# A change to a kernel

A Trainium2 kernel in raw Bass. Each change is traced through the code before it is run; then its result is given, and at the end why.

## The inputs

From the reference program:

~~~python
D_MODEL = 1024
BATCH = 1
SEQ = 256
DEPTH = 2
MEM_LEN = 256
HEAD_DIM = 64
ROPE_THETA = 10000.0
NORM_EPS = 1e-6
BLOCK = 128
SWA_HEADS = 8
SWA_KV_HEADS = 2
SWA_WINDOW = 128
MLA_HEADS = 8
MLA_Q_RANK = 384
MLA_KV_RANK = 256
MLA_NOPE_DIM = 64
MLA_ROPE_DIM = 32
MLA_V_DIM = 64
A_Q = SWA_HEADS * HEAD_DIM
A_KV = SWA_KV_HEADS * HEAD_DIM
EVEN_IN = A_Q + 2 * A_KV + MLA_Q_RANK + MLA_KV_RANK + MLA_ROPE_DIM
EVEN_SPLITS = [A_Q, A_Q + A_KV, A_Q + 2 * A_KV, A_Q + 2 * A_KV + MLA_Q_RANK,
               A_Q + 2 * A_KV + MLA_Q_RANK + MLA_KV_RANK]
EVEN_OUT = SWA_HEADS * HEAD_DIM + MLA_HEADS * MLA_V_DIM
DIL_HEADS = D_MODEL // HEAD_DIM
DIL_PATTERNS = ((128, 1), (512, 4), (2048, 16))
X_HEADS = 4
X_HEAD_DIM = 128
FFN_HIDDEN = -(-8 * D_MODEL // (3 * 256)) * 256
GRID_W = 64
CTX_LEN = 256
EPS = 1e-6
POOL_WINDOWS = (2, 4, 8, 16)
POOL_GROUPS = 4
POOL_GROUP_DIM = D_MODEL // 16
POOL_WIDTH = POOL_GROUPS * POOL_GROUP_DIM
SGU_CHUNK = 128
SGU_HEADS = 4
NA_KH = 8
def setup_inputs(seed=0):
    out = dict(first_inputs(seed))
    for name, value in second_inputs(seed + 1).items():
        if name != "x":
            out[name + "_2"] = value
    return out
def setup_inputs(seed=0):
    import zlib
    import numpy as np
    out = dict(_drawn_inputs(seed))
    spreads = {}
    factors = {'l0_mix_norm': 8.0,
     'l0_sinks': 7.463,
     'l0_q_norm': 8.0,
     'l0_kv_norm': 8.0,
     'l0_x_norm': 8.0,
     'l0_mem_norm': 8.0,
     'l0_ffn_norm': 6.231,
     'l1_mix_norm': 8.0,
     'l1_x_norm': 8.0,
     'l1_mem_norm': 8.0,
     'l1_ffn_norm': 6.571,
     'ctx_2': 21.48,
     'pool_scale_2': 2.708,
     'na_rpb_2': 7.528,
     'c_ctx_2': 8.0}
    for name, (base, spread) in spreads.items():
        noise = np.random.default_rng([zlib.crc32(name.encode()), seed]).standard_normal(out[name].shape)
        drawn = base * np.exp(spread * noise) if base else spread * noise
        out[name] = jnp.asarray(drawn.astype(out[name].dtype))
    for name, factor in factors.items():
        out[name] = (out[name] * factor).astype(out[name].dtype)
    return out
~~~

## The kernel

This version passes the check below. Parts that the changes do not touch are left out, as marked.

~~~python
from contextlib import ExitStack
import numpy as np
import concourse.bass as bass
from concourse import mybir
F32 = mybir.dt.float32
F32R = mybir.dt.float32r
I32 = mybir.dt.int32
ACT = mybir.ActivationFunctionType
ALU = mybir.AluOpType
AX = mybir.AxisListType
P = 128
D = 1024
KD = D // P
S = 256
# ... lines 15 to 20 left out
BANK = 512
SLOT = 2048
RING, PIECE, NFULL = 2 * SLOT, 1024, 8
# ... lines 24 to 47 left out
def constants():
# ... lines 49 to 88 left out
    spread = np.zeros((P, 4, P))
# ... lines 90 to 113 left out
def build(nc, A, out):
    vcol = vec_columns()
    ctx = ExitStack()
    with ctx:
        def sb(name, shape, dt=F32):
            return ctx.enter_context(nc.sbuf_tensor(name, shape, dt))
        def sem(name):
            return ctx.enter_context(nc.semaphore(name))
# ... lines 122 to 124 left out
        RAW = sb("raw", [P, RING])
# ... lines 126 to 131 left out
        ROPE = sb("rope", [P, 4, S])
        SM = sb("scores", [P, 4, BANK])
        RSTD = sb("rstd", [P, 2 * S])
        PT = sb("probs_t", [P, 2, 2, BANK])
        VEC = sb("vec", [P, 256])
        MODC = sb("mod", [P, 96, 2])
        MGAIN = sb("mgain", [P, 2, KD, 2])
        SILC = sb("silc", [P, KD, 32])
# ... lines 140 to 143 left out
        PSACC = [ctx.enter_context(nc.psum_tensor(f"acc{i}", [P, BANK], F32)) for i in range(4)]
        PSS = [ctx.enter_context(nc.psum_tensor(f"pss{i}", [P, BANK], F32)) for i in range(2)]
        PST = ctx.enter_context(nc.psum_tensor("pst", [P, BANK], F32))
        PSO = ctx.enter_context(nc.psum_tensor("pso", [P, BANK], F32))
# ... lines 148 to 155 left out
        ident, ones = const("ident"), const("ones")
        row_of_two = [bass.AP(tensor=ident.tensor, offset=ident.offset + e, ap=[[ident.ap[0][0], 2], [0, 64]])
                      for e in range(2)]
        def view(t, base, shape, p0=0, p1=P):
            n = 1
            for x in t.shape[1:]:
                n *= x
            dims, step = [], 1
            for k in reversed(shape):
                dims.insert(0, [step, k])
                step *= k
            assert base + step <= n
            return bass.AP(tensor=t[:].tensor, offset=p0 * n + base, ap=[[n, p1 - p0]] + dims)
        TMP = view(PT, 2 * BANK, (2, BANK))
        def wk(base, *shape, **kw):
            return view(WK, base, shape, **kw)
# ... lines 172 to 217 left out
        u_t = lambda T: wk(1024, 2, T)
        vs = wk(2048, 4, S)
        pool_a = wk(3072, NB, 4, S)
        po = wk(5120, 2, 2 * S)
        y_t = lambda T: wk(0, KD, T)
# ... lines 223 to 228 stand in the diff
        sgu_t = view(MASK, 0, (4, P))
        raw_sgu = view(MASK, 512, (4, P))
        wpool = view(MASK, 1024, (2, P))
# ... lines 232 to 237 left out
        order = []
        def kp(w):
            return w.rearrange("(k p) n -> p k n", p=P)
        def part(src, base, n, at=0):
            return (base, n, at, src)
        def unit(*parts, words=SLOT, split=True):
            order.append((split, words, parts))
        def full(w, cols=256):
# ... lines 246 to 258 stand in the diff
            n = FFN2 // P * T // 2048
# ... lines 260 to 296 left out
        for l in range(2):
# ... lines 298 to 305 left out
            for b, (name, kt) in enumerate(BR):
                for m in range(0, D, P):
                    unit(part(w[:, :, 2304 + b * D + m:2304 + b * D + m + P], 0, P),
                         part(kp(A[name][l])[:, :, m:m + P], 8 * P, P), words=(8 + kt) * P)
            full(A["w_o_2"][l])
            tiles = 2048 // T
            for kind, c in ffn2_turns(T):
                if kind == "in":
# ... lines 314 to 329 stand in the diff
        for i, u in enumerate(order):
            if u[0]:
                if i + 1 in ahead:
                    landing.append(i + 1)
# ... lines 334 to 338 left out
        def cut(u):
# ... lines 340 to 343 left out
            for base, parts in regions.items():
                n, kt = parts[0][0], parts[0][2].shape[1]
# ... lines 346 to 351 left out
        pieces, raw_at, landed, after, arrivals = {}, {}, {}, {}, []
# ... lines 353 to 429 left out
        w_full = [sem(f"w_full{i}") for i in range(NFULL)]
# ... lines 431 to 435 left out
        cols_free = sem("cols_free")
# ... lines 437 to 461 left out
        bn_done = sem("bn_done")
# ... lines 463 to 468 stand in the diff
        pad_zero = sem("pad_zero")
# ... lines 470 to 474 left out
        split_free = {}
# ... lines 476 to 481 stand in the diff
            per = BANK // T
# ... lines 483 to 518 left out
            turns[KD - 1] = list(range(min(n, KD - 2), KD))
            return turns
# ... lines 521 to 527 stand in the diff
                fence(pe, st)
            def take(kt, n, base=0):
                s = st["split"]
                assert order[st["unit"]][0]
                st["unit"] += 1
# ... lines 533 to 556 left out
            def arriving(groups, ready):
                kt = len(groups[0][0][1])
# ... lines 559 to 604 left out
            def turned(w, cols, src, kt, T, M=P, ready=None):
                wh, wl = w
                def group(m):
                    return lambda b: [
                        (b[0:M, T * j:T * j + T],
                         [((wh[:, k, cols[i]:cols[i] + M], wl[:, k, cols[i]:cols[i] + M]),
                           (src.high[:, k, 0:T], src.low[:, k, 0:T])) for k in range(kt)])
                        for j, i in enumerate(m)]
                groups_of([group(m) for m in banks(len(cols), T)], ready)
# ... lines 614 to 632 left out
            def modulate(accs, cols):
                u, q = st["unit"], st["freed"]
                assert not order[u][0]
                st["unit"] += 1
                if q % 2 and st["pair"] < q // 2:
                    columns()
                if q % 2 == 0:
                    pair_bank[q // 2], cols_bank[q // 2] = accs[q // 2 % 2], cols
                if q > 1 and q % 2 == 0 and accs[0] is accs[1]:
                    pe.wait_ge(rows_copied, q // 2)
                c, rows = 256 * (q % 2), KD // len(pieces[u])
                for k in range(KD):
                    r, n = 32 * (k % 4), k // rows
                    if k % rows == 0:
                        pe.wait_ge(w_full[landed[u, n][0]], landed[u, n][1])
                    at = raw_at[u, n] + 256 * (k % rows)
                    ins = mm(pair_bank[q // 2][r:r + 32, c:c + 256], SILC[:, k, :], RAW[:, at:at + 256],
                             start=k < 4, stop=k >= 4)
                ins.then_inc(w_free, 1)
                st["freed"] += 1
                for n in range(len(pieces[u])):
                    raw_free[u, n] = (w_free, st["freed"])
            def columns():
                p = st["pair"]
                st["pair"] += 1
                pe.wait_ge(rows_copied, p + 1)
                if p:
                    pe.wait_ge(cols_free, p)
# ... lines 661 to 666 stand in the diff
            def mean_square(sq, nt, T):
# ... lines 668 to 675 left out
            def spread(T, at=0, dst=PST, to=None, column=False):
# ... lines 677 to 679 left out
                pe.wait_ge(root_done, st["spread"])
# ... lines 681 to 702 left out
            def attention(tasks, mods=0, lead=None, tail=None, keys=None, ropes=None, late=None):
# ... lines 704 to 748 left out
                cols, rows, spare = (PSACC[(st["acc"] + i) % 4] for i in (1, 2, 3))
                out_banks[first] = [PSO, spare, rows, PSS[0]] if pairs == 2 else [PSO, spare]
                turn_banks[first] = [PST] if mods else [PST, cols]
                part = None
                for j in range(pairs + 2):
                    if 0 < j <= pairs:
                        turn(2 * j - 2)
                    if j + 1 < pairs:
# ... lines 757 to 759 left out
                        if j + 1 == late:
                            pe.wait_ge(rope_done, st["rope"])
# ... lines 762 to 767 left out
                    if j == pairs + 1 and tail is not None:
                        part = tail(stores)
# ... lines 770 to 780 left out
            def heads_product(stores):
                w, b = grid(take(KD, 256), KD, 256), bank()
                def part(lo, hi):
                    for k in range(lo, hi):
                        need(stores + k + 1)
                        for j in range(2):
                            c = slice(P * j, P * j + P)
                            dst, x = b[:, S * j:S * j + S], (ot.high[:, k, :], ot.low[:, k, :])
                            mm(dst, w[0][:, k, c], x[0], start=k == 0 and j == 0, stop=False)
                            mm(dst, w[0][:, k, c], x[1], start=False, stop=False)
                            ins = mm(dst, w[1][:, k, c], x[0], start=False, stop=k == KD - 1 and j == 1)
                    return ins
                def rest():
                    part(3, KD).then_inc(acc_full, 1)
# ... lines 795 to 817 left out
            def last_product(src, step):
                x, far = src.tokens(0, S), src.tokens(S, 2 * S)
                four = [P * j for j in range(4)]
                wa, a = grid(take(4, 512), 4, 512), st["split"] - 1
                turned(wa, four, x, 4, S)
# ... lines 823 to 829 stand in the diff
                for j in range(2):
                    c = slice(P * (2 + j), P * (3 + j))
                    ins = product(acc[:, S * j:S * j + S],
                                  [((wa[0][:, k, c], wa[1][:, k, c]), (far.high[:, k, :], far.low[:, k, :]))
                                   for k in range(4)])
                    if j == 0:
# ... lines 836 to 842 stand in the diff
                st["store"] += KD
# ... lines 844 to 861 left out
            nc.tensor.transpose(b[:, 128:244], raw_vec[0:116, 1, :], ident[0:116, 0:116]).then_inc(acc_full, 1)
            mean_square(sq_x, KD, S)
            spread(S)
            for l in range(2):
# ... lines 866 to 944 left out
                pe.wait_ge(cols_free, st["pair"])
# ... lines 946 to 983 left out
            for l in range(2):
                T = 2 * S if l == 0 else S
                blocks = list(range(T // P))
                if l == 0:
# ... lines 988 to 991 left out
                    wb, bb = grid(take(KD, 256), KD, 256), st["split"] - 1
# ... lines 993 to 1002 left out
                    straight(wb, 256, at_pair, KD, [0, 1])
                    split_free[bb] = (acc_full, st["acc"])
# ... lines 1005 to 1010 stand in the diff
                for h in range(4):
                    ins = nc.tensor.transpose(b[:, P * h:P * h + P], raw_sgu[:, h, :], ident)
# ... lines 1013 to 1071 left out
                pe.wait_ge(cols_free, st["pair"])
# ... lines 1073 to 1095 left out
                if l == 0:
                    tables_free.append(st["split"] + 8)
# ... lines 1098 to 1104 stand in the diff
                            if l:
                                side_by_side(1, at_pair, ready=ready)
# ... lines 1107 to 1112 left out
                    else:
                        need(done[c])
                        cols = SLOT // tiles
                        last = l == 1 and (kind, c) == ffn2_turns(T)[-1]
                        if l == 0 and (kind, c) == ffn2_turns(T)[-1]:
                            last_product(hidden(c, T), step)
                            continue
                        for m in range(D // cols):
                            if l:
# ... lines 1122 to 1136 stand in the diff
            st = {"phase": 0, "rot": 0, "task": 0, "acc": 0}
            go = lambda: fence(pool, st)
            nc.gpsimd.memset(EPSC[:], EPS).then_inc(pad_zero, 1)
            nc.gpsimd.memset(SILC[:], 0.0).then_inc(pad_zero, 1)
            def skew():
# ... lines 1142 to 1144 left out
                for l in range(2):
                    pool.dma_start(lines[:, l, 48:79],
                                   A["na_rpb_2"][l].rearrange("h r c -> (h r) c")).then_inc(skew_w, 16)
# ... lines 1148 to 1153 left out
            def rope(raw, cosv, name):
                for g, r in zip(rotated[name], raw):
                    pool.wait_ge(acc_full, g + 1)
                    nc.gpsimd.tensor_tensor(r, r, cosv(r), ALU.mult).then_inc(rot_done, 1)
                    st["rot"] += 1
                    pool.wait_ge(rot_done, st["rot"])
            def attention(tasks, lead=None):
                slots, first = prob_slots(tasks), st["task"]
                for n, t in enumerate(tasks):
# ... lines 1163 to 1166 left out
                    nc.gpsimd.tensor_scalar(p, p, STAT[:, n % len(slots), 6:7], None, ALU.mult).then_inc(p_done, 1)
                st["task"] += len(tasks)
            def bias(l):
# ... lines 1170 to 1179 left out
                for i in range(NB * NA_H):
                    pool.wait_ge(w_low, split_pieces[bias_split[l] + i])
                    row = BIAS[:, i // NA_H, i % NA_H, :]
                    nc.gpsimd.tensor_tensor(row, row, win, ALU.add).then_inc(bias_done, 1)
# ... lines 1184 to 1192 left out
            for l in range(2):
# ... lines 1194 to 1197 left out
                rope(na_raw(2 * S if l == 0 else S), cos_axial, f"na{l}")
                attention(na_tasks(l))
# ... lines 1200 to 1206 stand in the diff
                    (first_in, A["vec_a"], raw_vec[0:117, 0, :]), (first_in, A["vec_b"], raw_vec[0:116, 1, :]),
                    (first_in, A["consts"][:, P:NFIRST], CST[:, P:NFIRST]),
                    (const_in, bass.AP(tensor=A["positions"].tensor, offset=0, ap=[[0, P], [1, S]]),
                     SM[:, 2, 0:S].bitcast(I32)),
                    (const_in, A["consts"][:, NFIRST:NCONST], CST[:, NFIRST:NCONST])):
# ... lines 1212 to 1217 left out
            def split_piece(s, n):
                u = split_ids[s]
                w0, nw, _ = pieces[u][n]
                act.wait_ge(w_full[landed[u, n][0]], landed[u, n][1])
                r = raw_at[u, n]
                nc.scalar.activation(WH[:, s % NSPLIT, w0:w0 + nw], RAW[:, r:r + nw], ACT.Copy).then_inc(w_high, 1)
            def split(n=1):
                for _ in range(n):
                    s = st["split"]
                    if s >= len(split_ids):
                        return
                    st["split"] += 1
                    u = split_ids[s]
                    if s >= NSPLIT:
                        act.wait_ge(*split_free[s - NSPLIT])
                    for n in range(len(pieces[u])):
                        split_piece(s, n)
            def copy_out(dst, src=lambda b: b[:, 0:BANK], scale=1.0):
                b, free = bank()
                nc.scalar.activation(dst, src(b), ACT.Copy, scale=scale).then_inc(free, 1)
# ... lines 1238 to 1266 left out
            def gained_highs(units, gain, n=4):
                nc.scalar.activation(SCRATCH[:, st["roots"] % 11:st["roots"] % 11 + 1], EPSC[:], ACT.Sqrt)
                st["roots"] += 1
                for u in range(units):
                    if u < units - 1:
                        split()
                    for i in range(n * u // units, n * (u + 1) // units):
# ... lines 1274 to 1276 left out
                        for k in tiles:
                            st["store"] += 1
                            nc.scalar.activation(at_pair.high[:, k, 0:S], XC[:, k, 0:S], ACT.Copy,
                                                 scale=VEC[:, gain + k:gain + k + 1]).then_inc(high_done, 1)
# ... lines 1281 to 1290 left out
            def highs(dsts, ready=None):
                for d in dsts:
# ... lines 1293 to 1299 left out
                    nc.scalar.activation(d.high, tmp_like(i, d.high), ACT.Copy).then_inc(high_done, 1)
# ... lines 1301 to 1317 left out
            def attention(tasks, mods=0, lead=None):
# ... lines 1319 to 1334 left out
                def probs(n):
# ... lines 1336 to 1341 left out
                    nc.scalar.activation(PT[:, j % 2, n % 2, 0:w], b[:, 0:w], ACT.Copy).then_inc(t_copied, 1)
# ... lines 1343 to 1363 left out
            def merged_high(T, k):
                st["store"] += 1
# ... lines 1366 to 1371 stand in the diff
                    st["pair"] += 1
                    act.wait_ge(w_free, 2 * p + 2)
                    nc.scalar.activation(RSTD[:], pair_bank[p][:], ACT.Copy).then_inc(rows_copied, 1)
# ... lines 1375 to 1383 left out
            nc.scalar.activation(VEC[:, 128:244], b[:, 128:244], ACT.Copy).then_inc(free, 1)
# ... lines 1385 to 1390 left out
            for l in range(2):
                if l == 0:
# ... lines 1393 to 1400 left out
                    nc.scalar.activation(ROOTED, VEC[:, f:f + KD], ACT.Square).then_inc(gain_done, 1)
# ... lines 1402 to 1410 left out
                    nc.scalar.activation(kr[:, 0, :], b[64:96, S:2 * S], ACT.Copy).then_inc(free, 1)
# ... lines 1412 to 1423 left out
                    nc.scalar.activation(ROPE[:], ROPE[:], ACT.Sin).then_inc(sin_done, 1)
# ... lines 1425 to 1539 left out
            for l in range(2):
# ... lines 1541 to 1608 left out
                residual_squares(4, sq2 if T == 2 * S else sq1, T)
                root(KD, T)
# ... lines 1611 to 1623 stand in the diff
                                    nc.scalar.activation(SM[:, st["sig"] % 2, S * j:S * j + S], b[:, S:2 * S],
# ... lines 1625 to 1630 stand in the diff
                                if m or c or n[0]:
                                    act.wait_ge(stored, st["store"])
                                nc.scalar.activation(SM[:, i % 2, :], b[:], ACT.Relu).then_inc(relu_done, 1)
                                st["sig"] += 1
                                highs([hidden(c, T).tiles(m + n[0], m + n[-1] + 1)],
# ... lines 1636 to 1644 stand in the diff
                            st["roots"] += 1
                            for u in range(4):
# ... lines 1647 to 1653 left out
                            nc.scalar.activation(RCOL, RCOL, ACT.Sqrt, scale=1.0 / D, bias=EPSC[:]).then_inc(fin_root, 1)
                            act.wait_ge(fin_root, 3)
                            for j in range(2):
                                y = out_nat[:, 1, BANK * j:BANK * j + BANK]
                                nc.scalar.activation(y, y, ACT.Copy, scale=RCOL[:, 1:2]).then_inc(fin_out, 1)
                                act.wait_ge(fin_out, j + 1)
                                act.dma_start(out[0, P:2 * P, BANK * j:BANK * j + BANK], y).then_inc(out_sem, 16)
# ... lines 1661 to 1669 stand in the diff
                            st["acc"] = g + 1
# ... lines 1671 to 1676 left out
                            half_squares(1, g, 0)
# ... lines 1678 to 1696 stand in the diff
            BIG = 3.0e38
# ... lines 1698 to 1717 left out
            def split(n=1):
                for _ in range(n):
                    s = st["split"]
                    if s >= len(split_ids):
                        return
                    st["split"] += 1
                    for n in range(len(pieces[split_ids[s]])):
                        split_piece(s, n)
# ... lines 1726 to 1749 left out
            def inverted(T, at=0):
# ... lines 1751 to 1754 left out
                V.reciprocal(RSTD[:, at:at + w], RSTD[:, at:at + w]).then_inc(root_done, 1)
            def spreaded():
                st["spread"] += 1
                dve.wait_ge(spread_done, st["spread"])
# ... lines 1759 to 1792 left out
            def plain_norm(src, dst, gain=None, at=0):
                rstd(S, at)
                for k in range(KD):
                    if gain is None:
                        ins = V.tensor_tensor(dst[:, k, :], src[:, k, 0:S], PST[:, at:at + S], ALU.mult)
                    else:
                        ins = V.scalar_tensor_tensor(dst[:, k, :], src[:, k, 0:S], VEC[:, gain + k:gain + k + 1],
                                                     PST[:, at:at + S], ALU.mult, ALU.mult)
                link(ins)
# ... lines 1802 to 1808 stand in the diff
                for d in dsts:
# ... lines 1810 to 1837 left out
            def times_row(dst, g, scale=1.0):
                dve.wait_ge(acc_full, g + 1)
                V.scalar_tensor_tensor(dst, PSACC[g % 4][:].rearrange("p (a n) -> p a n", a=2), scale, RROW2, ALU.mult,
                                       ALU.mult).then_inc(acc_free[g % 4], 1)
# ... lines 1842 to 1858 left out
            def modulation(upto):
                while st["mod"] < upto:
                    p = st["mod"]
                    st["mod"] += 1
                    dve.wait_ge(cols_full, p + 1)
                    bm = vcol["b_mod_2"] + 4 * p
                    bias = VEC[:, bm:bm + 4]
                    new = MODC[:, 4 * p:4 * p + 4, :]
                    parts = cols_bank[p][:].rearrange("p (c g r) -> p c r g", c=4, r=32)[:, :, 0:2, :]
                    V.tensor_reduce(new, parts, AX.X, ALU.add).then_inc(cols_free, 1)
# ... lines 1869 to 1874 stand in the diff
                dve.wait_ge(rope_done, st["turned"])
            def key_turned():
                b, free = bank()
                V.tensor_tensor(kr_turned[:, 0, :], b[64:96, 0:S], sin_mla(kr)[:, 0, :], ALU.mult).then_inc(free, 1)
# ... lines 1879 to 1884 left out
            def rope(raw, sinv):
                dve.wait_ge(stored, st["store"])
                for i, r in enumerate(raw):
# ... lines 1888 to 1892 left out
                    V.tensor_tensor(tmp, rot, sinv(r), ALU.mult).then_inc(free, 1)
# ... lines 1894 to 1897 left out
            def final_tiles(u):
# ... lines 1899 to 1901 left out
                for t in (1, 0):
# ... lines 1903 to 1905 left out
                    V.tensor_tensor(out_nat[:, t, c], OUT_T[t][u // 2][:, S * (u % 2):S * (u % 2) + S], out_gain[:, c],
                                    ALU.mult).then_inc(fin_y, 1)
# ... lines 1908 to 1943 left out
            def attention(tasks, mods=0, lead=None, both=False, between=()):
# ... lines 1945 to 1970 left out
                def inverse(n):
# ... lines 1972 to 1979 left out
                    if both:
                        p = slots[n % len(slots)][:, 0:S]
                        V.tensor_scalar(p, p, stat[:, 6:7], None, ALU.mult).then_inc(p_done, 1)
                    p, c = slots[n % len(slots)][:, S:2 * S], 5 + t["nq"]
                    V.tensor_scalar(p, p, stat[:, c:c + 1], None, ALU.mult).then_inc(p_done_dve, 1)
# ... lines 1985 to 2020 left out
            def angle(i):
# ... lines 2022 to 2036 left out
                if i == 3:
                    V.tensor_copy(STAT[:, 0, 0:1], ROPE[:, 0, 0:1]).then_inc(angles, 1)
            for k in range(KD):
                g = st["acc"] + k // 2
                dve.wait_ge(acc_free[g % 4], g // 4 + 1)
                V.tensor_tensor(sq_x[:, k, :], XC[:, k, 0:S], XC[:, k, 0:S], ALU.mult).then_inc(sq_done, 1)
            st["acc"] += 5
            for l in range(2):
# ... lines 2045 to 2127 left out
                for kind, c in ffn_turns:
                    tiles = FFN_CHUNKS[c][1]
                    if kind == "in":
                        for m in range(0, tiles, 2):
# ... lines 2132 to 2146 left out
                            V.tensor_tensor(TMP[:, i % 2, :].rearrange("p (a n) -> p a n", a=2), gate,
                                            b[:].rearrange("p (a n) -> p a n", a=2), ALU.mult).then_inc(free, 1)
# ... lines 2149 to 2178 left out
            for l in range(2):
                T = 2 * S if l == 0 else S
                if l == 0:
# ... lines 2182 to 2185 left out
                    st["acc"] += 3
# ... lines 2187 to 2192 stand in the diff
                nb = T // P
# ... lines 2194 to 2198 left out
                for b in range(nb):
                    V.tensor_scalar(vs[:, b, :], vs[:, b, :], BN[:, b, 6:7], BN[:, b, 8:9], ALU.subtract,
                                    ALU.mult).then_inc(ln_done, 1)
# ... lines 2202 to 2215 left out
                for s in range(T // S):
# ... lines 2217 to 2220 left out
                    V.tensor_scalar(t[:, 1, :], b[:, S:2 * S], VEC[:, ps + 1:ps + 2], None, ALU.mult).then_inc(free, 1)
# ... lines 2222 to 2225 left out
                for s in range(T // S):
# ... lines 2227 to 2229 left out
                    V.tensor_tensor(TMP[:, i % 2, :].rearrange("p (a n) -> p a n", a=2),
                                    b[:, 0:BANK].rearrange("p (a n) -> p a n", a=2),
                                    u_t(T)[:, :, c], ALU.mult).then_inc(free, 1)
# ... lines 2233 to 2246 left out
                for b3 in range(3):
                    for m in range(KD):
# ... lines 2249 to 2260 left out
                        V.tensor_tensor(tmp if b3 else y, SM[:, i % 2, 0:T], b[:, 0:T], ALU.mult).then_inc(free, 1)
# ... lines 2262 to 2280 left out
                        split()
# ... lines 2282 to 2297 stand in the diff
                                st["sig"] += 1
                                for j in range(2):
                                    b, free = bank()
                                    st["relu"] += 1
                                    dve.wait_ge(relu_done, st["relu"])
                                    half = s[:, S * j:S * j + S]
                                    V.tensor_tensor(half, half, b[:, 0:S], ALU.add).then_inc(free, 1)
# ... lines 2305 to 2309 left out
                            for n in banks(2, T) if l == 0 else ():
                                b, free = bank()
                                st["relu"] += 1
                                dve.wait_ge(relu_done, st["relu"])
                                i = room()
# ... lines 2315 to 2320 stand in the diff
                    else:
                        if l == 0 and (kind, c) == ffn2_turns(T)[-1]:
                            mod_gain(1, 0)
                        nu = D * tiles // SLOT
                        nbk = 8 * T // BANK
                        last = l == 1 and (kind, c) == ffn2_turns(T)[-1]
                        if l == 0 and (kind, c) == ffn2_turns(T)[-1]:
# ... lines 2328 to 2336 stand in the diff
                            mod_tiles(1, 0, singles[0:2], S, hold=True)
                            residual_half(2, 48 * l + 40, 1)
                            mod_tiles(1, 0, singles[2:3], S, k=2, hold=True)
                            split()
# ... lines 2341 to 2346 stand in the diff
                            for m in banks(8, T)[i * nbk // nu:(i + 1) * nbk // nu]:
                                if l:
# ... lines 2349 to 2362 stand in the diff
            V.reciprocal(RCOL, RCOL).then_inc(fin_root, 1)
            dve.wait_ge(fin_root, 3)
            for j in range(2):
# ... lines 2366 to 2368 left out
                V.tensor_scalar(y, y, RCOL[:, 0:1], None, ALU.mult).then_inc(fin_half, 1)
            assert st["split"] == len(split_ids)
        @block.sync
        def _(sp):
            def rows(name):
                return A[name][0].rearrange("(b p) d -> p b d", p=P)
            def small_tables(l):
                sp.wait_ge(w_low, split_pieces[tables_free[l]])
                sp.wait_ge(pad_zero, 4 + l)
                sp.dma_start(raw_sgu, A["sgu_w_2"][l].rearrange("h p q -> p h q")).then_inc(sgu_in, 16)
                for g in range(4):
                    lo = 64 * (g % 2)
                    sp.dma_start(wpool[lo:lo + 64, g // 2, lo:lo + 64], A["w_pool_2"][l, g]).then_inc(b2_in, 16)
                sp.dma_start(sgu_b.rearrange("e (i p) -> e i p", i=2),
                             A["sgu_b_2"][l].rearrange("(i e) p -> e i p", e=2)).then_inc(b2_in, 16)
                sp.dma_start(pool_a, A["pool_m"].rearrange("p (b g t) -> p b g t", b=NB, g=4)).then_inc(b2_in, 16)
            sp.dma_start(nat[0], rows("x")).then_inc(x_in, 16)
            for at, i in enumerate(landing):
# ... lines 2387 to 2389 left out
                if at == NSPLIT:
                    sp.dma_start(nat[1], rows("mem")).then_inc(mem_in, 16)
                    sp.dma_start(nat[2], rows("ctx_2")).then_inc(ctx_in, 16)
                    sp.dma_start(MASK[:], A["masks"]).then_inc(masks_in, 16)
# ... lines 2394 to 2435 left out
~~~

## The check

Each version is built for the chip and then run in the instruction-level simulator with its race detector on. The run must end, and the outputs must be finite and agree with the reference within bounds. A version can fail by a data race, a semaphore race, a deadlock, NaN or inf, wrong values, a read of memory that it has not written, or a refusal by the build. The simulator fills memory that was never written with NaN and refuses most reads of bytes that still belong to an earlier tile.

## Change 1, to the kernel above

~~~diff
--- before.py
+++ after.py
@@ -223,6 +223,10 @@
         out_nat, out_gain = wk(0, NB, D), wk(2048, D)
         OUT_T = ((PSS[0], PSO), (PSS[1], PST))
         lines = wk(0, 2, 127, p1=120)
+        def vectors(q):
+            return 2 if q < 2 else 1
+        def mod_sum(q, s):
+            return wk(D * q, D) if s else (view(ROPE, 0, (D,)) if q % 2 == 0 else wk(2 * D, D))
         sgu_b = PT[0:2, 0, 0, 0:S]
         sgu_rows = bass.AP(tensor=sgu_b.tensor, offset=sgu_b.offset,
                            ap=[list(sgu_b.ap[0]), [P, 2], [0, NB], [1, P]])
@@ -246,13 +250,21 @@
             kt = w.shape[0] // P
             for c in range(0, w.shape[1], cols):
                 unit(part(kp(w)[:, :, c:c + cols], 0, cols), words=kt * cols)
-        mod_units = [(l, c) for l in range(2) for c in range(0, 6 * D, 256)]
+        mod_units = [(0, c) for c in range(0, 6 * D, 256)]
         mod_used, ahead = [], []
         def modulation(n):
             for l, c in mod_units[len(mod_used):len(mod_used) + n]:
                 unit(part(kp(A["w_mod_2"][l])[:, :, c:c + 256], 0, 256), split=False)
                 mod_used.append(1)
         MODS = 8
+        late_mods = []
+        def late_modulation():
+            q, j = (len(late_mods) // 8, len(late_mods) % 8) if len(late_mods) < 16 else \
+                (2 + (len(late_mods) - 16) // 4, 2 * ((len(late_mods) - 16) % 4))
+            n = 1 if q < 2 else 2
+            unit(part(kp(A["w_mod_2"][1])[:, j:j + n, D * q:D * q + D], 0, D), words=n * D, split=False)
+            late_mods.append((q, j, n))
+            ahead.append(len(order) - 1)
         FFN_CHUNKS = [(0, 8), (8, 8), (16, 6)]
         ffn_turns = [("in", 0), ("in", 1), ("out", 0), ("in", 2), ("out", 1), ("out", 2)]
         def ffn2_turns(T):
@@ -314,16 +326,14 @@
                     for m in range(P * tiles * c, P * tiles * (c + 1), 256):
                         unit(part(kp(A["w_ff1_2"][l])[:, :, m:m + 256], 0, 256))
                         if l == 0:
-                            modulation(1)
-                            ahead.append(len(order) - 1)
+                            late_modulation()
                 else:
                     cols = SLOT // tiles
                     for m in range(0, D, cols):
                         unit(part(kp(A["w_ff2_2"][l])[:, tiles * c:tiles * (c + 1), m:m + cols], 0, cols))
-                        if l == 0 and m == 0:
-                            modulation(1)
-                            ahead.append(len(order) - 1)
-        assert len(mod_used) == len(mod_units)
+                        if l == 0:
+                            late_modulation()
+        assert len(mod_used) == len(mod_units) and late_mods[-1] == (5, 6, 2)
         split_ids = [i for i, u in enumerate(order) if u[0]]
         landing = split_ids[0:NSPLIT]
         nth = 0
@@ -463,6 +473,8 @@
         ln_root = sem("ln_root")
         ln_done = sem("ln_done")
         skew_w = sem("skew_w")
+        mod_added, mod_summed, mod_known = sem("mod_added"), sem("mod_summed"), sem("mod_known")
+        late_copied, late_turned = sem("late_copied"), sem("late_turned")
         bias_in = sem("bias_in")
         sgu_in = sem("sgu_in")
         b2_in = sem("b2_in")
@@ -476,6 +488,8 @@
         rotated = {}
         ffn_split, bias_split, tables_free = [], [], []
         raw_free = {}
+        mod_ready = [16, 32, 40, 48, 56, 64]
+        mod_end = [sum(q <= p for q, j, n in late_mods) for p in range(6)]
         pair_bank, cols_bank = {}, {}
         block = ctx.enter_context(nc.Block())
         def banks(m, T):
@@ -521,7 +535,7 @@
         @block.tensor
         def _(pe):
             st = {"phase": 0, "acc": 0, "unit": 0, "split": 0, "task": 0, "sq": 0, "freed": 0, "store": 0,
-                  "pair": 0, "rope": 0, "spread": 0}
+                  "pair": 0, "rope": 0, "spread": 0, "steps": 0}
             mm = nc.tensor.matmul
             waited = [0]
             def go():
@@ -661,6 +675,27 @@
                 for c in range(4):
                     ins = nc.tensor.transpose(cols_bank[p][:, P * c:P * c + P], RSTD[:, P * c:P * c + P], ident)
                 ins.then_inc(cols_full, 1)
+            def late_rows(q):
+                if q:
+                    pe.wait_ge(late_copied, q)
+                pe.wait_ge(mod_added, mod_ready[q])
+                for s in range(vectors(q)):
+                    for j in range(4):
+                        ins = mm(PSO[32 * j:32 * j + 32, S * s:S * s + S], ones[:, 0:32],
+                                 mod_sum(q, s)[:, S * j:S * j + S], start=True, stop=True)
+                ins.then_inc(mod_summed, 1)
+            def late_columns(q):
+                if q:
+                    pe.wait_ge(mod_known, q)
+                pe.wait_ge(late_copied, q + 1)
+                for c in range(2 * vectors(q)):
+                    ins = nc.tensor.transpose(PSS[1][:, P * c:P * c + P], RSTD[:, P * c:P * c + P], ident)
+                ins.then_inc(late_turned, 1)
+            def late_step(step):
+                if step - 3 in mod_end:
+                    late_columns(mod_end.index(step - 3))
+                if step - 2 in mod_end:
+                    late_rows(mod_end.index(step - 2))
             def all_columns():
                 while st["pair"] < st["freed"] // 2:
                     columns()
@@ -823,7 +858,7 @@
                 step()
                 wb, b = grid(take(4, 512), 4, 512), st["split"] - 1
                 turned(wb, four, x, 4, S)
-                all_columns()
+                step()
                 turned(wa, four[0:2], far, 4, S)
                 mean_square(sq_half[0], KD, S)
                 acc = bank()
@@ -836,7 +871,10 @@
                         spread(S)
                 ins.then_inc(acc_full, 1)
                 split_free[a] = (acc_full, st["acc"])
-                turned(wb, four, far, 4, S)
+                turned(wb, four[0:2], far, 4, S)
+                late_columns(4)
+                late_rows(5)
+                turned(wb, four[2:4], far, 4, S)
                 split_free[b] = (acc_full, st["acc"])
             def one_by_one():
                 base = st["store"]
@@ -1005,6 +1043,7 @@
                     mean_square(sq_last, KD, S)
                 else:
                     values(1, blocks=blocks, ready=one_by_one())
+                    late_columns(5)
                     values(1, blocks=blocks)
                 b = bank()
                 pe.wait_ge(sgu_in, 16 * (l + 1))
@@ -1098,7 +1137,10 @@
                 pe.wait_ge(max_done, st["task"])
                 def step():
                     if l == 0:
-                        modulate((PSO, PSS[0]), PSS[1])
+                        assert not order[st["unit"]][0]
+                        st["unit"] += 1
+                        st["steps"] += 1
+                        late_step(st["steps"])
                 for kind, c in ffn2_turns(T):
                     if kind == "in":
                         for m in range(tiles // 2):
@@ -1122,15 +1164,11 @@
                                 side_by_side(1, hidden(c, T), kt=tiles)
                             else:
                                 project(1, hidden(c, T), T, m=cols // P, kt=tiles)
-                            if m == 0:
-                                step()
+                            step()
                             if last and m:
                                 turn_out(m - 1, st["acc"] - 3)
                         if last:
                             turn_out(3, st["acc"] - 1)
-                if l == 0:
-                    all_columns()
-                    pe.wait_ge(cols_free, st["pair"])
             assert st["unit"] == len(order)
         @block.gpsimd
         def _(pool):
@@ -1200,7 +1238,7 @@
         @block.scalar
         def _(act):
             st = {"phase": 0, "chain": 0, "acc": 0, "task": 0, "sig": 0, "split": 0, "store": 0, "res": [], "lot": 0,
-                  "pair": 0, "roots": 0}
+                  "pair": 0, "roots": 0, "steps": 0}
             go = lambda: fence(act, st)
             for done, src, dst in (
                     (ident_in, A["consts"][:, 0:P], CST[:, 0:P]),
@@ -1366,6 +1404,14 @@
                 st["val"] += 1
                 act.wait_ge(val_done, st["val"])
                 nc.scalar.activation(merged(T).high[:, k, 0:T], y_t(T)[:, k, :], ACT.Copy).then_inc(high_done, 1)
+            def late_copy(q):
+                act.wait_ge(mod_summed, q + 1)
+                n = S * vectors(q)
+                nc.scalar.activation(RSTD[:, 0:n], PSO[:, 0:n], ACT.Copy).then_inc(late_copied, 1)
+            def late_step():
+                st["steps"] += 1
+                if st["steps"] - 3 in mod_end:
+                    late_copy(mod_end.index(st["steps"] - 3))
             def modulation_rows(upto):
                 while st["pair"] < upto:
                     p = st["pair"]
@@ -1611,13 +1657,9 @@
                 split()
                 shifted_highs(l, 1, T)
                 tiles = 2048 // T
-                steps = 2 * st["pair"]
                 for kind, c in ffn2_turns(T):
                     if kind == "in":
                         for m in range(0, tiles, 2):
-                            if l == 0:
-                                modulation_rows((steps - 1) // 2)
-                                steps += 1
                             if l:
                                 for j in range(2):
                                     b, free = bank()
@@ -1625,6 +1667,8 @@
                                                          ACT.Copy).then_inc(relu_done, 1)
                                 st["sig"] += 1
                                 highs([hidden(c, T).tiles(m, m + 2)])
+                            if l == 0:
+                                late_step()
                             for n in banks(2, T) if l == 0 else ():
                                 b, free = bank()
                                 g, i = st["acc"] - 1, st["sig"]
@@ -1636,9 +1680,6 @@
                                       ready=(acc_free[g % 4], g // 4 + 1))
                             split()
                     else:
-                        if l == 0:
-                            modulation_rows((steps - 1) // 2)
-                            steps += 1
                         if l and (kind, c) == ffn2_turns(T)[-1]:
                             split(2)
                             nc.scalar.activation(SCRATCH[:, st["roots"] % 11:st["roots"] % 11 + 1], EPSC[:], ACT.Sqrt)
@@ -1661,9 +1702,10 @@
                         elif (kind, c) == ffn2_turns(T)[-1]:
                             nc.scalar.activation(SCRATCH[:, st["roots"] % 11:st["roots"] % 11 + 1], EPSC[:], ACT.Sqrt)
                             st["roots"] += 1
+                            late_step()
                             half_squares(0, st["acc"], 0)
                             half_squares(0, st["acc"] + 1, 2)
-                            modulation_rows(len(mod_units) // 2)
+                            late_copy(4)
                             half_squares(0, st["acc"] + 2, 4)
                             half_squares(0, st["acc"] + 3, 6)
                             g = st["acc"] + 4
@@ -1678,19 +1720,21 @@
                             shifted_highs(1, 0, S, singles[4:8], k=4)
                             split()
                             half_squares(1, g + 2, 2)
+                            late_copy(5)
                             half_squares(1, g + 3, 4)
                             half_squares(1, g + 4, 6)
                         else:
                             st["acc"] += 8
-                            split(D * tiles // SLOT)
-                if l == 0:
-                    modulation_rows(len(mod_units) // 2)
+                            for m in range(D * tiles // SLOT):
+                                if l == 0:
+                                    late_step()
+                                split()
             act.wait_ge(out_sem, 32)
             assert st["split"] == len(split_ids)
         @block.vector
         def _(dve):
             st = {"phase": 0, "chain": 0, "acc": 0, "task": 0, "rot": 0, "sig": 0, "split": 0, "store": 0, "mod": 0,
-                  "relu": 0, "turned": 0, "spread": 0}
+                  "relu": 0, "turned": 0, "spread": 0, "added": 0, "known": 0}
             go = lambda: fence(dve, st)
             V = nc.vector
             pending = []
@@ -1802,7 +1846,7 @@
             def mod_gain(l, which):
                 gcol = vcol[f"norm{which + 1}_g_2"] + 8 * l
                 m = 48 * l + 24 * which + 8
-                for s in range(2):
+                for s in range(1 if l and which else 2):
                     link(V.scalar_tensor_tensor(MGAIN[:, which, :, s], MODC[:, m:m + 8, s], 1.0,
                                                 VEC[:, gcol:gcol + 8], ALU.add, ALU.mult))
             def mod_tiles(l, which, dsts, T, s0=0, k=0, hold=False):
@@ -1869,6 +1913,35 @@
                     dve.wait_ge(cols_free, p + 1)
                     V.tensor_tensor(new, new, bass.AP(tensor=bias.tensor, offset=bias.offset,
                                                       ap=[list(bias.ap[0]), list(bias.ap[1]), [0, 2]]), ALU.add)
+            late_ops = [(n, i, s) for n, (q, j, kt) in enumerate(late_mods) for i in range(kt) for s in range(vectors(q))]
+            def late_op():
+                n, i, s = late_ops[st["added"]]
+                (q, j, kt), u = late_mods[n], ahead[n]
+                late_known(sum(end <= n - 4 for end in mod_end))
+                dve.wait_ge(w_full[landed[u, i][0]], landed[u, i][1])
+                w, acc, part = RAW[:, raw_at[u, i]:raw_at[u, i] + D], mod_sum(q, s), SILC[:, j + i, s:s + 1]
+                if j + i == 0:
+                    if q > 1:
+                        dve.wait_ge(mod_summed, q - 1)
+                    ins = V.tensor_scalar(acc, w, part, None, ALU.mult)
+                else:
+                    dve.wait_ge(mod_added, st["added"] - vectors(q) + 1)
+                    ins = V.scalar_tensor_tensor(acc, w, part, acc, ALU.mult, ALU.add)
+                st["added"] += 1
+                ins.then_inc(mod_added, 1)
+                raw_free[u, i] = (mod_added, st["added"])
+            def late_known(upto):
+                while st["known"] < upto:
+                    q = st["known"]
+                    st["known"] += 1
+                    dve.wait_ge(late_turned, q + 1)
+                    m, bm = 48 + KD * q, vcol["b_mod_2"] + 48 + KD * q
+                    for s in range(vectors(q)):
+                        cols = PSS[1][:, S * s:S * s + S].rearrange("p (c j r) -> p j c r", c=2, r=32)[:, :, :, 0]
+                        ins = V.tensor_tensor(MODC[:, m:m + KD, s].rearrange("p (j c) -> p j c", c=2), cols,
+                                              VEC[:, bm:bm + KD].rearrange("p (j c) -> p j c", c=2), ALU.add)
+                    ins.then_inc(mod_known, 1)
+                    dve.wait_ge(mod_known, q + 1)
             def turned(ins):
                 st["turned"] += 1
                 ins.then_inc(rope_done, 1)
@@ -2187,6 +2260,7 @@
                     inverted(S, P)
                 else:
                     split(2)
+                    late_known(6)
                     g = st["acc"] + 1
                     st["acc"] += 2
                     dve.wait_ge(acc_free[g % 4], g // 4 + 1)
@@ -2282,16 +2356,9 @@
                 mod_norm(l, 1, T)
                 split()
                 tiles = 2048 // T
-                steps = 2 * st["mod"]
                 for kind, c in ffn2_turns(T):
-                    if l == 0 and kind == "out":
-                        modulation((steps - 2) // 2)
-                        steps += 1
                     if kind == "in":
                         for m in range(0, tiles, 2):
-                            if l == 0:
-                                modulation((steps - 2) // 2)
-                                steps += 1
                             if l:
                                 i = room()
                                 s = SM[:, st["sig"] % 2, :]
@@ -2315,6 +2382,7 @@
                                 V.tensor_tensor(TMP[:, i % 2, :], SM[:, st["sig"] % 2, :], b[:], ALU.mult)\
                                     .then_inc(free, 1)
                                 st["sig"] += 1
+                                late_op()
                                 pending.append((i, hidden(c, T).tiles(m + n[0], m + n[-1] + 1), None))
                                 flush()
                             split()
@@ -2328,9 +2396,8 @@
                             singles = single_chunks()
                             for i in range(4):
                                 residual_half(2 * i, 48 * l + 40, 0)
-                                if i == 1:
-                                    modulation(len(mod_units) // 2 - 1)
-                            modulation(len(mod_units) // 2)
+                                late_op()
+                            late_known(4)
                             residual_half(0, 48 * l + 40, 1)
                             inverted(S)
                             spreaded()
@@ -2341,6 +2408,7 @@
                             mod_tiles(1, 0, singles[3:8], S, k=3)
                             split()
                             residual_half(4, 48 * l + 40, 1)
+                            late_known(5)
                             residual_half(6, 48 * l + 40, 1)
                             continue
                         for i in range(nu):
@@ -2349,14 +2417,14 @@
                                     residual_sums(m, 48 * l + 40)
                                 else:
                                     residual_bank(m, 48 * l + 40, T)
+                                    if m[0] % 2 == 0:
+                                        late_op()
                             if i < nu - 1 or (kind, c) != ffn2_turns(T)[-1]:
                                 split()
                             if last and i:
                                 final_tiles(i - 1)
                         if last:
                             final_tiles(3)
-                if l == 0:
-                    modulation(len(mod_units) // 2)
             dve.wait_ge(fin_sq, 8)
             V.tensor_reduce(RCOL, STAT[:, 0:2, 0:4], AX.X, ALU.add).then_inc(fin_root, 1)
             dve.wait_ge(fin_root, 2)
~~~

### Trace

Step 1. The hunks in order.
- Helpers `vectors(q)` and `mod_sum(q, s)` place row sums in ROPE and WK.
- `mod_units` keeps layer 0 only; `late_modulation()` adds layer-1 units of one or two k tiles.
- Each layer-0 FFN unit, `in` and `out`, is followed by one late unit; the assert is changed.
- New semaphores: `mod_added`, `mod_summed`, `mod_known`, `late_copied`, `late_turned`.
- `mod_ready` and `mod_end` are tables of counts.
- PE: `late_rows` (PSO), `late_columns` (RSTD to PSS[1]), `late_step`; a second `step()` in `last_product`, plus explicit `late_columns(4)`, `late_rows(5)`, and later `late_columns(5)`. The old `modulate` and `all_columns` calls leave this loop.
- ACT: `late_copy` (PSO to RSTD) and `late_step`, plus explicit `late_copy(4)` and `late_copy(5)`.
- DVE: `late_op`, `late_known`; `mod_gain` for layer 1's second norm does one vector; `late_known(4)`, `(5)`, `(6)` are placed.

Step 2. Number of units. For l = 0, T = 512 and `tiles` = 2048 // 512 = 4. One `in` chunk spans 512 columns, so 2 units of 256; one `out` chunk has `cols` = 512, so 2 units. The assert wants the last entry (5, 6, 2). The first 16 entries cover q = 0 and 1, and then each q takes 4 entries, so (5, 6, 2) is entry 32. That is 8 `in` chunks and 8 `out` chunks at 2 units each. The assert holds only at 32.

Step 3. Counts of DVE products. q = 0 or 1: one k tile, two vectors, 2 ops per unit. q of 2 or more: two k tiles, one vector, 2 ops per unit. Sums reach 16, 32, 40, 48, 56, 64, equal to `mod_ready`. Calls of `late_op`: an `in` chunk has 2 trips of m with `banks(2, 512)` giving 2 banks each, so 4; an `out` chunk has 8 banks of which the even ones call, so 4; the last turn has four calls. The total is 8*4 + 7*4 + 4 = 64. This agrees.

Step 4. Is the accumulation chain ordered? For two vectors, op index 2 (j = 1, s = 0) waits `mod_added` >= 2 - 2 + 1 = 1, which is the completion of op 0, the previous update of the same `acc`. For one vector the wait is for the preceding op. A same-engine read after write needs this wait, as the Trainium skill's Vector engine page says, and the wait is present. The scalar `SILC[:, j + i, s:s + 1]` is [P, 1] in SBUF, a legal pointer scalar.

Step 5. Does a new q overwrite a sum still being read? ROPE's view serves even q, WK at 2048 serves odd q above 0, and WK at 0 and 1024 serves s = 1. Starting q = 2 waits `mod_summed` >= 1, so q = 0's matmuls have read ROPE. Starting q = 3 waits for 2. ROPE holds 4*256 = 1024 words, so the view fits. Whether other WK users overlap 0 to 3072 in this stretch lies partly in lines left out.

Step 6. Steps on the PE. `mod_end` = [8, 16, 20, 24, 28, 32]. `late_step(step)` does columns when `step - 3` is in the table and rows when `step - 2` is.
- Step 10: `late_rows(0)`, waiting `mod_added` >= 16. Step 11: `late_columns(0)`.
- Steps 18 and 19: q = 1. Steps 22 and 23: q = 2. Steps 26 and 27: q = 3.
- Step 30: `late_rows(4)`, `mod_added` >= 56. Step 31: 31 - 3 = 28, so `late_columns(4)`.
Before the last `out` turn there are 16 + 14 = 30 steps. `assert not order[st["unit"]][0]` with `take`'s opposite assert fixes one step per late unit.

Step 7. The last turn on the PE. `last_product` takes `wa`, calls `step()` (31), takes `wb`, calls `step()` (32). Step 31 already runs `late_columns(4)` and raises `late_turned` to 5. Later the new lines call `late_columns(4)` again, raising it to 6, then `late_rows(5)`. Does ACT double its side too? ACT steps: 16 from `in`, 14 from `for m in range(D * tiles // SLOT)` with 1024*4 // 2048 = 2 per turn, so 30. In the last turn its `late_step()` makes 31, and 31 - 3 = 28 gives `late_copy(4)`. The explicit `late_copy(4)` follows after two `half_squares`. So q = 4 is copied twice, and `late_copied` becomes 5, then 6.

Step 8. What orders the second copy? It waits only `act.wait_ge(mod_summed, 5)`, true since step 30. It writes `RSTD[:, 0:256]`. The step-31 transposes on the PE read RSTD after `late_copied` >= 5, the first copy's increment. No wait on `late_turned` or `mod_known` stands on ACT in these lines. The two squares before it concern groups `st["acc"]` and `st["acc"] + 1`, the products of `turned(wa, four, x, 4, S)`, issued before the step. So the ACT write and the PE read of RSTD have no order: a race.

Step 9. The other ends of the same fault. `late_rows(5)` waits `late_copied` >= 5, met by the first copy, and writes PSO, which the second copy reads; that wait does not cover the pair, which is ordered by the squares that `mean_square(sq_half[0])` waits for. `late_columns(5)` waits `late_copied` >= 6, met by the duplicate of q = 4, not by `late_copy(5)`, so its transposes can read RSTD while ACT writes it. `late_known(6)` waits `late_turned` >= 6, already met by the second `late_columns(4)`, so that wait no longer stands for the transposes of q = 5. DVE also writes `RSTD` in `inverted(S)`, at the same columns as q = 4, before the PE's repeated transposes, so these may turn rstd data.

Step 10. Could it hang instead? Every wait is met early by the additional increments, so none starves: `late_rows(5)` needs 64 ops, which the last turn's four calls supply, and `mod_known` >= 4 comes from `late_known(4)`. No hang follows. The increments of `late_copied` all come from ACT in order, so the semaphore itself is well ordered; only its meaning is off by one.

Step 11. Weighing. The double handling of q = 4 at step 31 is fixed by the counts and lies on every schedule. It leaves ACT's RSTD write unordered with the PE's transposes, and the surplus count then lets q = 5's transposes read early. Wrong modulation columns would follow, but the race detector should meet the unordered accesses first. The forecast is a data race.

Verdict before the run: it fails with a data race (chance of passing: 9 in 100).

### Result

The version failed with a data race.

~~~text
RaceCondition: Single-core race (core 0)
WRITE(rstd) without proper synchronization with prior op READ(rstd) which is PE instruction #9406, but this WRITE is only synchronized with PE instructions through #9405.
Prior Instruction I-10640 :  PE Matmult wait:S[late_copied]>=5 out=[dt.float32@pss1_set:[[512, 128], [1, 128]]] in=[dt.float32@cst_set:[[1922, 128], [1, 128]], dt.float32@rstd_set:[[512, 128], [1, 128]]] start_tensor_calc=True stop_tensor_calc=True is_transpose=True tile_size=(128, 128) tile_position=(0, 0) 
Current Instruction I-16479 : ACT Activation wait:S[mod_summed]>=5 out=[dt.float32@rstd_set:[[512, 128], [1, 256]]] in=[dt.float32@pso_set:[[512, 128], [1, 256]], 0, 1, 0] func=ActivationFunctionType.Copy  update:S[late_copied]++1
~~~

## Trying a fix

Steps 7 and 8 found this. I-10640 is a step-31 transpose of q = 4 after `late_copied` >= 5; I-16479 is the explicit `late_copy(4)` after `mod_summed` >= 5. Both explicit q = 4 calls must go, since the norm reuses RSTD before that `late_columns(4)`.

~~~diff
--- before.py
+++ after.py
@@ -873,5 +873,4 @@
                 split_free[a] = (acc_full, st["acc"])
                 turned(wb, four[0:2], far, 4, S)
-                late_columns(4)
                 late_rows(5)
                 turned(wb, four[2:4], far, 4, S)
@@ -1706,5 +1705,4 @@
                             half_squares(0, st["acc"], 0)
                             half_squares(0, st["acc"] + 1, 2)
-                            late_copy(4)
                             half_squares(0, st["acc"] + 2, 4)
                             half_squares(0, st["acc"] + 3, 6)
~~~

Step 31 alone now copies and transposes q = 4. `late_copied` and `late_turned` reach 6 only through q = 5, so `late_columns(5)` and `late_known(6)` wait for the right events. `late_copy(5)` follows `late_rows(5)`, hence the transposes and the spread. No wait exceeds its increments. The remaining risk is q = 5: its RSTD copy stays live into layer 1, where left-out lines may reuse it. Chance of passing: 72 in 100.

The patched version passed the check.

The run confirms that nothing printed needed the second handling of q = 4, and that no hidden fault fails the check. The patch cures the fault by removing the two duplicate calls. It adds no wait and gives up no part of the change's aim. No run tested either hunk alone, and the patched version was not run on a chip. The explicit `late_known(4)` is a harmless leftover.

## Why change 1 failed

The deciding rule is the message's: a write must be ordered after an earlier read of the same bytes. Before the change, the loop `while st["pair"] < upto` copied each pair once, and its wait `act.wait_ge(w_free, 2 * p + 2)` put that copy after the previous pair's transposes.

The reported copy probably rewrites the same bytes, because PSO still holds q = 4. A chip would likely be harmed by the same doubling (not run). The repeated transposes come after `inverted(S)` has written RSTD and refill PSS[1], while `late_known(5)` waits only `late_turned` >= 5, already met. By the Trainium skill's PSUM page, if the PE write and the DVE read meet in that bank at the same time, the result is a collision error with wrong reads.

The trace in hindsight. Steps 7 and 8 decided it, naming the very pair reported. Two statements in step 10 are wrong. First, `mod_known` >= 4 does not come from the explicit `late_known(4)`, which stands after the halves that read `wb`'s products, while PE waits for it at step 31, before `wb`. It comes from `late_op`, whose `late_known(sum(end <= n - 4 for end in mod_end))` already reaches 4 at n = 28, in the turn before, so the conclusion that nothing hangs there still stands. Step 10 also says too much in "Every wait is met early by the additional increments": only `late_copied` and `late_turned` get surplus increments, while the waits on `mod_added`, `mod_summed` and `mod_known` are met by their ordinary ones. The recount gives 32 units, 64 products and steps 30 and 31 as stated.

The failing run confirms step 8 and stopped before it could test the hazards of step 9. The patched version lacks those hazards because the duplicates are gone. Step 9 left out that `late_known(5)` can meet the repeated transposes in PSS[1]. Step 2 leaned on the left-out body of `ffn2_turns`, fixed through the assert, and step 5 left other WK users open; the patched version's pass reports no fault there.

To carry over. When a change runs per-group work from a step counter and also by explicit calls at the tail, list which group each step number fires and check that every group's copy and transposes run exactly once, since a duplicate can touch the buffer while it is in use and can let later counting waits pass one group early.
